# A change to a kernel

A Trainium2 kernel in raw Bass. Each change is traced through the code before it is run; then its result is given, and at the end why.

## The inputs

From the reference program:

~~~python
D_MODEL = 1024
BATCH = 1
SEQ = 512
DEPTH = 2
DEC_BATCH = 8
DEC_SEQ = 8
PAST_LEN = 4096
PAGE_SIZE = 128
N_MIXERS = 2
N_A_LAYERS = (DEPTH + 1) // 2
N_B_LAYERS = DEPTH // 2
HEAD_SIZE = 64
RWKV_HEADS = D_MODEL // HEAD_SIZE
DECAY_LORA = 64
AAA_LORA = 64
GATE_LORA = 128
GN_EPS = 6.4e-4
CONV_WIDTH = 31
LN_EPS = 1e-5
N_KEYS = 128
N_EXPERTS = N_KEYS * N_KEYS
PEER_HEADS = 8
PEER_TOPK = 16
PEER_DQ = 256
PEER_DK_HALF = PEER_DQ // 2
PEER_BLOCK = 128
RMS_EPS = 1e-6
kernel_name = "rwkv7_conformerconv_peer_hybrid_step"
_drawn_inputs = setup_inputs
def setup_inputs(seed: int = 0) -> dict:
    key = jax.random.key(seed)
    ks = iter(jax.random.split(key, 64))
    f32 = jnp.float32
    nrm = lambda shape, scale: jax.random.normal(next(ks), shape, f32) * scale
    D, A, Bn = D_MODEL, N_A_LAYERS, N_B_LAYERS
    H, N = RWKV_HEADS, HEAD_SIZE
    return {
        "x_prompt": nrm((BATCH, SEQ, D), 1.0),
        "x_sample": nrm((DEC_BATCH, DEC_SEQ, D), 1.0),
        "state_wkv": nrm((A, DEC_BATCH, H, N, N), 0.5),
        "state_shift": nrm((A, DEC_BATCH, D), 1.0),
        "state_conv": nrm((Bn, DEC_BATCH, CONV_WIDTH - 1, D), 0.5),
        "rwkv_mu": jax.random.uniform(next(ks), (A, 6, D), f32),
        "rwkv_w_rkv": nrm((A, 3, D, D), D ** -0.5),
        "rwkv_w0": nrm((A, D), 0.5) - 1.0,
        "rwkv_w1": nrm((A, D, DECAY_LORA), D ** -0.5),
        "rwkv_w2": nrm((A, DECAY_LORA, D), 0.5 * DECAY_LORA ** -0.5),
        "rwkv_a0": nrm((A, D), 0.1),
        "rwkv_a1": nrm((A, D, AAA_LORA), D ** -0.5),
        "rwkv_a2": nrm((A, AAA_LORA, D), 0.5 * AAA_LORA ** -0.5),
        "rwkv_g1": nrm((A, D, GATE_LORA), D ** -0.5),
        "rwkv_g2": nrm((A, GATE_LORA, D), GATE_LORA ** -0.5),
        "rwkv_k_k": 0.85 + nrm((A, D), 0.05),
        "rwkv_k_a": 1.0 + nrm((A, D), 0.05),
        "rwkv_r_k": nrm((A, H, N), 0.1),
        "rwkv_ln_w": 1.0 + nrm((A, D), 0.05),
        "rwkv_ln_b": nrm((A, D), 0.01),
        "rwkv_w_o": nrm((A, D, D), D ** -0.5),
        "conv_w_pw1": nrm((Bn, D, 2 * D), D ** -0.5),
        "conv_b_pw1": nrm((Bn, 2 * D), 0.01),
        "conv_w_dw": nrm((Bn, CONV_WIDTH, D), CONV_WIDTH ** -0.5),
        "conv_b_dw": nrm((Bn, D), 0.01),
        "conv_ln_g": 1.0 + nrm((Bn, D), 0.05),
        "conv_ln_b": nrm((Bn, D), 0.01),
        "conv_w_pw2": nrm((Bn, D, D), D ** -0.5),
        "conv_b_pw2": nrm((Bn, D), 0.01),
        "norm_mix": 1.0 + nrm((DEPTH, D), 0.05),
        "norm_ffn": 1.0 + nrm((DEPTH, D), 0.05),
        "peer_w_q": nrm((DEPTH, D, PEER_HEADS * PEER_DQ), D ** -0.5),
        "peer_sub_keys": nrm((DEPTH, PEER_HEADS, 2, N_KEYS, PEER_DK_HALF), PEER_DK_HALF ** -0.5),
        "peer_u": nrm((DEPTH, N_EXPERTS, D), D ** -0.5),
        "peer_v": nrm((DEPTH, N_EXPERTS, D), PEER_HEADS ** -0.5),
        "norm_final": 1.0 + nrm((D,), 0.05),
    }
def setup_inputs(seed=0):
    import zlib
    import numpy as np
    out = dict(_drawn_inputs(seed))
    spreads = {}
    factors = {'rwkv_ln_b': 2.774,
     'conv_b_pw1': 4.516,
     'conv_b_dw': 3.308,
     'conv_ln_b': 4.989,
     'conv_b_pw2': 3.636}
    for name, (base, spread) in spreads.items():
        noise = np.random.default_rng([zlib.crc32(name.encode()), seed]).standard_normal(out[name].shape)
        drawn = base * np.exp(spread * noise) if base else spread * noise
        out[name] = __import__('jax').numpy.asarray(drawn.astype(out[name].dtype))
    for name, factor in factors.items():
        out[name] = (out[name] * factor).astype(out[name].dtype)
    return out
~~~

## The kernel

This version passes the check below. Parts that the changes do not touch are left out, as marked.

~~~python
import concourse.bass as bass
from concourse import mybir
from contextlib import ExitStack
import numpy as np
F32 = mybir.dt.float32
U32 = mybir.dt.uint32
ALU = mybir.AluOpType
ACT = mybir.ActivationFunctionType
AX = mybir.AxisListType
P = 128
D = 1024
C = D // P
T = 512
SB, ST = 8, 8
NS = SB * ST
N = T + NS
HALF = N // 2
NB = T // P
HD = 64
# ... lines 20 to 31 left out
class Steps:
    def __init__(self, sem, names, start=0, a_pass_ahead=False):
        self.sem, self.names, self.next = sem, list(names), 0
        self.start = len(self.names) if a_pass_ahead else start
    def value(self, name, i=0):
        return i * len(self.names) + (self.start + self.names.index(name) + 1)
    def all_before(self, i):
        return i * len(self.names) + self.start
    def before(self, name, i):
        assert self.start == len(self.names)
        return i * len(self.names) + (self.names.index(name) + 1)
    def begin(self, engine):
        assert self.start and self.next == 0
        engine.sem_inc(self.sem, self.start)
    def at(self, name):
        assert self.names[self.next] == name, (name, self.names[self.next])
        self.next = (self.next + 1) % len(self.names)
        return self.sem
class Region:
    def __init__(self, tensor, at=0):
        self.tensor, self.at = tensor, at
    def cut(self, *shape, parts=P, dtype=F32):
        n = int(np.prod(shape))
        view = self.tensor[0:parts, self.at:self.at + n]
        self.at += n
        assert self.at <= self.tensor.shape[1], (self.at, self.tensor.shape)
        if dtype != F32:
            view = view.bitcast(dtype)
        if len(shape) == 2:
            view = view.rearrange("p (a b) -> p a b", b=shape[1])
        if len(shape) == 3:
            view = view.rearrange("p (a b c) -> p a b c", b=shape[1], c=shape[2])
        return view
def halves(view):
    return view.rearrange("p (a b) -> p a b", b=HALF)
def of_banks(psum, bank, parts=slice(0, P)):
# ... lines 68 to 70 left out
def rmsnorm(nc, K, gain, out, store=None, ahead=()):
    n = K.name()
    x_in, constants = K.x_in, K.constants
    act_s = Steps(K.sem(f"{n}_act"), [f"square{c}" for c in range(C)] + ["root"])
    pe_s = Steps(K.sem(f"{n}_pe"), [f"summed{c}" for c in range(C)])
    dve_s = Steps(K.sem(f"{n}_dve"), [f"scaled{c}" for c in range(C)])
# ... lines 77 to 79 left out
    with nc.Block() as block:
        @block.scalar
        def _(act):
# ... lines 83 to 89 left out
            act.activation(halves(root), of_banks(K.ps, 0), ACT.Sqrt,
                                      bias=K.eps[:, 0:1], scale=1.0 / D).then_inc(act_s.at("root"), 1)
# ... lines 92 to 120 left out
    K.x_in, K.constants, K.level_in = [K.sem(f"x_in{j}") for j in range(C // 2)], K.sem("constants_loaded"), K.sem("level_in")
# ... lines 122 to 132 left out
def wkv(nc, K, I, normed, low_in, xm, y_out, hid_wa, hid_g, R, xm_at, wo_done, x_back, low2, prm, low_loaded, prm_loaded, wl):
    f = lambda: R.cut(N)
    r_s, k_s, sg, sq, kk, cum, lprev, kf = f(), f(), f(), f(), f(), f(), f(), f()
    av, v_s, nrm = f(), f(), f()
    dead_at = R.at
    e_pos, e_neg, e_prev, factors = f(), f(), f(), R.cut(4, N)
    at, rt, bt, kt = (factors[:, j, :] for j in range(4))
    ba, rk = lprev, sq
    ln = R.cut(2, 2)
    sc, esc = R.cut(3 * NB + SB), K.esc
    tmp_at = R.at
    ptok = R.cut(3, NB, P)
# ... lines 145 to 147 left out
    XT, XTd = R.cut(2, NB, P), R.cut(2, NB, HD)
    g_at = R.at
    G, RB, RK = (R.cut(2, NB, P) for _ in range(3))
    state = R.cut(P)
# ... lines 152 to 155 left out
    assert Q0.at <= dead_at + 3 * N
    Q3 = Region(K.x.rearrange("p c n -> p (c n)"))
    in_turn = lambda pair, last: [pair[i % 2] for i in range(C - 1)] + [last]
    Z = Region(K.arena, xm_at)
# ... lines 160 to 169 stand in the diff
    low_mu = M.cut(C, P)
    assert M.at <= l_at + 4 * NB * HD and K.low_at >= g_at
    low, shift, new_shift = K.low, K.shift, K.new_shift
    xx = K.x
    rows_ready, shift_stored = K.sem("mix_rows_ready"), K.sem("mix_stored")
    mix_dve = Steps(K.sem("mix_dve"), ["steps"] + [f"{x}{k}" for x in ("key", "receptance", "value", "gate") for k in range(C)])
# ... lines 176 to 181 stand in the diff
        for i in range(C):
            for x in steps:
                n = i + x.startswith("+") - x.startswith("-")
                if 0 <= n < C:
                    names.append(f"{x.lstrip('+-')}.{n}")
        return names + [f"{x[1:]}.{C - 1}" for x in steps if x.startswith("-")]
    pe_s = Steps(K.sem("wkv_pe"), passes("wa0 wa1 n1 n0 g",
                 ["bonus"] + [f"gram_{x}{e}" for x in ("L", "LT", "G", "RB", "RK") for e in range(2)]
                 + [x for l in range(1, LEVELS) for x in (f"y{l}_0", f"y{l}_1",
                                                         {1: "tok_v", 2: "tok_b", 3: "tok_k", LEVELS - 1: "+k0"}.get(l),
                                                         f"dXT{l}_0", f"dXT{l}_1") if x]
                 + "R0 +wa0 +wa1 U0 Y0 S0 R1 +k1 U1 Y1 S1 +r0 R2 U2 Y2 S2 +r1 +n1 +n0 R3 U3 +v0 Y3 S3 mean +v1 +g var".split()))
    act_s = Steps(K.sem("wkv_act"), passes("k0 k1 w0 a0 w1 a1 r0 r1 n1 n0 exps v0 v1 g",
                  ["gram_L0", "gram_L1"]
                  + [x for l in range(1, LEVELS) for x in (f"y{l}_0", f"y{l}_1",
                                                          {1: "tok_v", 2: "tok_b", 3: "tok_k"}.get(l)) if x]
                  + "+k0 R0 +w0 +a0 +w1 +a1 U0 R1 U1 +k1 +exps +r0 R2 U2 +r1 +n1 +n0 R3 U3 +v0 Y +v1 ysq +g sd".split()))
    dve_s = Steps(K.sem("wkv_dve"), passes("logs kf kk rk factors",
                  ["bonus"] + [f"{x}{e}" for x in ("maskLT", "level0_") for e in range(2)]
                  + [f"gram{x}{e}" for x in ("G", "RB", "RK") for e in range(2)]
                  + [f"XT{l}_{e}" for l in range(1, LEVELS - 2) for e in range(2)] + ["-y"]
                  + [f"XT{l}_{e}" for l in (LEVELS - 2, LEVELS - 1) for e in range(2)]
                  + "state0 +logs state1 +kf state2 state3 +kk +rk yc +factors".split()))
    pool_s = Steps(K.sem("wkv_pool"), passes("", ["s_factors", "s_copies"]
                   + [f"co{l}_{e}" for l in range(1, LEVELS - 1) for e in range(2)] + ["XT_sides"]))
    assert NB == 4 and SLEVELS == 3
    ps = K.ps
    Y_AT, D_AT = P, 2 * P
    lev = lambda l, t: K.level[:, 2 * l + t, :]
    of_head = lambda e: slice(HD * e, HD * e + HD)
    of_half = lambda h: slice(h * HALF, (h + 1) * HALF)
    of_prompt = lambda h: slice(h * T // 2, (h + 1) * T // 2)
    K_BANK, R_BANK, N_BANK, V_BANK, WA_BANK = (2, 3), (2, 3), (5, 4), (6, 7), ((4, 5), (6, 7))
    in_two = lambda view: view.rearrange("p (a b) -> p a b", a=2)
    block_half = lambda b, j: slice(b * P + j * HD, b * P + (j + 1) * HD)
    by_block = lambda view: view.rearrange("p (b f) -> p b f", b=NB)
    def later(view, l):
        if len(view.shape) == 3:
            return view.rearrange("p e (g two r) -> p e g two r", two=2, r=2 ** l)[:, :, :, 1, :]
        return view.rearrange("p (g two r) -> p g two r", two=2, r=2 ** l)[:, :, 1, :]
    def packed(view, l):
        if len(view.shape) == 3:
            return view.rearrange("p e (g r) -> p e g r", r=2 ** l)
        return view.rearrange("p (g r) -> p g r", r=2 ** l)
# ... lines 226 to 232 stand in the diff
            yield
        dve.drain()
        tt(y, y, sd[i][:, at], ALU.mult)
        yield
        dve.drain()
        dve.tensor_scalar(y, y, ln[:, i % 2, 0:1], ln[:, i % 2, 1:2], ALU.mult, ALU.add)
        yield
        dve.drain()
        tt(y, y, bon[i][:, at], ALU.add)
        yield
        dve.drain()
        for h in range(2):
            if at.start <= h * T // 2 < at.stop:
                last = tt(y_out[h][:, i, 0:T // 2], yc[i][:, of_prompt(h)], g_s[i][:, of_prompt(h)], ALU.mult)
        if at.stop == T:
            last.then_inc(dve_s.at(f"y.{i}"), 1)
        else:
            last.then_inc(y_half, 1)
        yield
    with nc.Block() as block:
        @block.sync
        def _(sp):
            weight = (1, 0, 2)
            sp.wait_ge(rows_ready, 1)
            sp.dma_start(I["o_shift"], new_shift).then_inc(shift_stored, 16)
            for i in range(C):
                if i < C - 1:
                    for j, name in enumerate(("k1", "r1", "v1")):
# ... lines 261 to 264 left out
                        sp.dma_start(K.w[j], I["w_rkv"][3 * (i + 1) + weight[j]]).then_inc(wl[j], 16)
                    sp.wait_ge(act_s.sem, act_s.value(f"k1.{i}"))
                    sp.wait_ge(dve_s.sem, dve_s.value(f"rk.{i}"))
                    sp.dma_start(prm, I["cpar"][i + 1]).then_inc(prm_loaded, 16)
                    sp.wait_ge(pe_s.sem, pe_s.value(f"g.{i}"))
                    sp.dma_start(low2, I["low2"][i + 1]).then_inc(low_loaded, 16)
                else:
# ... lines 272 to 285 stand in the diff
        def _(pe):
            def project(n, src, j, h, name, bank):
                for k in range(C):
                    last = pe.matmul(ps[:, bank, 0:HALF], K.w[j][:, k, :], src[:, k, of_half(h)], start=k == 0, stop=k == C - 1)
# ... lines 290 to 292 left out
            def norm_sums(n, h):
                pe.matmul(ps[:, N_BANK[h] if n else 2 + h, 0:HALF], K.headones, sq[:, of_half(h)], start=True, stop=True).then_inc(pe_s.at(f"n{h}.{n}"), 1)
# ... lines 295 to 309 left out
                        pe.wait_ge(mix_dve.sem, mix_dve.value("steps"))
# ... lines 311 to 339 left out
            def front(n):
# ... lines 341 to 359 left out
            def gate_terms(n):
                pe.wait_ge(act_s.sem, act_s.value(f"n0.{n}"))
                for h in range(2):
                    last = pe.matmul(ps[:, 4 + h, 0:HALF], low2[:, 1, :], hid_g[:, of_half(h)], start=True, stop=True)
                last.then_inc(pe_s.at(f"g.{n}"), 1)
# ... lines 365 to 373 left out
            def tokens(i, name, src, bank):
                for b in range(NB):
                    last = pe.transpose(ps[:, bank, b * P:(b + 1) * P], src[:, b * P:(b + 1) * P], K.ident)
                last.then_inc(pe_s.at(f"{name}.{i}"), 1)
            def output_so_far():
# ... lines 379 to 386 stand in the diff
                        yield
            first_front()
            gate_terms(0)
            for i in range(C):
                ahead = front(i + 1) if i < C - 1 else output_so_far()
                def fill(count):
                    for _ in range(count):
                        next(ahead, None)
                pe.wait_ge(act_s.sem, act_s.value(f"v1.{i}"))
                pe.wait_ge(dve_s.sem, dve_s.value(f"rk.{i}"))
# ... lines 397 to 403 left out
                bank = {("G", 0): 0, ("G", 1): 1, ("RB", 0): 2, ("RB", 1): 6, ("RK", 0): 3, ("RK", 1): 7}
# ... lines 405 to 418 left out
                for l in range(1, LEVELS):
# ... lines 420 to 442 left out
                    if l == 1:
                        pe.wait_ge(dve_s.sem, dve_s.value(f"gramRB1.{i}"))
                        tokens(i, "tok_v", v_s, 6)
                    if l == 2:
                        pe.wait_ge(dve_s.sem, dve_s.value(f"gramRK1.{i}"))
                        tokens(i, "tok_b", bt, 7)
# ... lines 449 to 456 stand in the diff
                            for e in range(2):
                                for j in range(1 if corner else 2):
                                    q, width = of_head(j ^ e), HD if corner else HD // 2
                                    last = pe.matmul(ps[of_head(j), 4 * g + e, D_AT + b * width:D_AT + (b + 1) * width],
# ... lines 461 to 471 stand in the diff
                    last.then_inc(pe_s.at(f"R{b}.{i}"), 1)
                def rows_U(b):
                    pe.wait_ge(act_s.sem, act_s.value(f"R{b}.{i}"))
                    if b == 0:
# ... lines 476 to 493 stand in the diff
                pe.wait_ge(dve_s.sem, dve_s.value(f"XT{LEVELS - 1}_1.{i}"))
                rows_R(0)
                fill(3)
                rows_U(0)
                fill(3)
                rows_Y_S(0)
                fill(2)
                rows_R(1)
                fill(3)
# ... lines 503 to 541 stand in the diff
                act.wait_ge(pe_s.sem, pe_s.value(f"wa{h}.{n}"))
                w_bank, a_bank = WA_BANK[h] if n else (2, 3)
                act.activation(sg[:, of_half(h)], ps[:, w_bank, 0:HALF], ACT.Sigmoid, bias=prm[:, W0:W0 + 1]).then_inc(act_s.at(f"w{h}.{n}"), 1)
                act.activation(av[:, of_half(h)], ps[:, a_bank, 0:HALF], ACT.Sigmoid, bias=prm[:, A0:A0 + 1]).then_inc(act_s.at(f"a{h}.{n}"), 1)
# ... lines 546 to 562 left out
            def value(n, h):
                if n:
                    act.wait_ge(pe_s.sem, pe_s.value(f"v{h}.{n}"))
                    act.wait_ge(pool_s.sem, pool_s.value(f"s_copies.{n - 1}"))
                else:
                    act.wait_ge(mix_pe.sem, mix_pe.value("value"))
                act.activation(v_s[:, of_half(h)], ps[:, V_BANK[h] if n else h, 0:HALF], ACT.Copy).then_inc(act_s.at(f"v{h}.{n}"), 1)
# ... lines 570 to 579 left out
            for k in range(C):
                for j in range(2):
                    last = act.activation(low_mu[:, k, of_head(j)], low[:, k, of_head(j)], ACT.Copy,
                                          scale=K.par[:, MU0 + 3 + j, k:k + 1])
# ... lines 584 to 605 left out
            def gate_terms(n):
                act.wait_ge(pe_s.sem, pe_s.value(f"g.{n}"))
# ... lines 608 to 614 stand in the diff
                for e, bank in enumerate((6, 7)):
                    act.wait_ge(pe_s.sem, pe_s.value(f"gram_L{e}.{i}"))
                    act.activation(L[:, e], by_block(ps[:, bank, 0:NB * HD]), ACT.Copy)
                    act.activation(L_low[HD:P, e], by_block(ps[HD:P, bank, NB * HD:2 * NB * HD]), ACT.Copy).then_inc(act_s.at(f"gram_L{e}.{i}"), 1)
                for l in range(1, LEVELS):
                    for g in range(2):
# ... lines 621 to 636 stand in the diff
                rows_R(0)
                if more:
# ... lines 639 to 646 stand in the diff
                        exps(n, part)
# ... lines 648 to 655 stand in the diff
                    key_norm(n, 0)
                rows_R(3)
# ... lines 658 to 677 stand in the diff
        def _(dve):
            tt, ts, stt = dve.tensor_tensor, dve.tensor_scalar, dve.scalar_tensor_tensor
            def neighbours():
                dve.wait_ge(low_in, 32)
                hs, xs = (v[:, :, T:N].rearrange("p c (b t) -> p c b t", t=ST) for v in (normed, xx))
# ... lines 683 to 687 left out
                last.then_inc(mix_dve.at("steps"), 1)
# ... lines 689 to 691 left out
            def logs(n):
# ... lines 693 to 719 left out
            def unit_key(n):
                dve.drain()
                stt(out=kk, in0=k_s, scalar=prm[:, K_K:K_K + 1], in1=nrm, op0=ALU.mult, op1=ALU.mult).then_inc(dve_s.at(f"kk.{n}"), 1)
            def bonus_terms(n):
                dve.wait_ge(act_s.sem, act_s.value(f"r1.{n}"))
                stt(out=rk, in0=r_s, scalar=prm[:, R_K:R_K + 1], in1=kf, op0=ALU.mult, op1=ALU.mult).then_inc(dve_s.at(f"rk.{n}"), 1)
            def key_factors(n):
                dve.wait_ge(act_s.sem, act_s.value(f"exps.{n}"))
                if n:
                    dve.wait_ge(pool_s.sem, pool_s.value(f"s_copies.{n - 1}"))
                tt(ba, kk, av, ALU.mult)
                tt(kt, kf, e_neg, ALU.mult)
                dve.drain()
                tt(bt, ba, e_neg, ALU.mult)
# ... lines 734 to 740 stand in the diff
            for k in range(C):
                mix(1, xm[1][:, k, :], k).then_inc(mix_dve.at(f"key{k}"), 1)
# ... lines 743 to 761 left out
            for i in range(C):
                n, more = i + 1, i < C - 1
                behind = last_norm(i - 1) if i else iter(())
# ... lines 765 to 767 left out
                for e in range(2):
                    dve.wait_ge(pe_s.sem, pe_s.value(f"gram_LT{e}.{i}"))
                    tt(XTd[:, e], by_block(ps[:, 4 + e, 0:NB * HD]), unsq(lev(0, 1), 1, NB), ALU.mult).then_inc(dve_s.at(f"maskLT{e}.{i}"), 1)
                dve.drain()
                for e in range(2):
                    tt(XTd[:, e], XTd[:, e], unsq(K.ident2, 1, NB), ALU.add).then_inc(dve_s.at(f"level0_{e}.{i}"), 1)
                banks = {("G", 0): 0, ("G", 1): 1, ("RB", 0): 2, ("RB", 1): 6, ("RK", 0): 3, ("RK", 1): 7}
                for name, dst, mask in (("G", G, K.m_before), ("RB", RB, K.m_upto), ("RK", RK, K.m_upto)):
                    for e in range(2):
                        dve.wait_ge(pe_s.sem, pe_s.value(f"gram_{name}{e}.{i}"))
                        tt(dst[:, e], by_block(ps[:, banks[name, e], :]), unsq(mask, 1, NB), ALU.mult).then_inc(dve_s.at(f"gram{name}{e}.{i}"), 1)
                if i:
                    dve.wait_ge(p_stored, i * 32)
                dve.memset(state, 0.0)
                for l in range(1, LEVELS):
                    for g in range(2):
                        dve.wait_ge(pe_s.sem, pe_s.value(f"dXT{l}_{g}.{i}"))
                        if l < LEVELS - 1:
                            rows = later(XTd[:, :, 2 * g:2 * g + 2].rearrange("p e b f -> p e (b f)"), l)
                            tt(rows, rows, packed(ps[:, 4 * g:4 * g + 2, D_AT:D_AT + HD], l), ALU.add).then_inc(dve_s.at(f"XT{l}_{g}.{i}"), 1)
                        else:
                            dve.tensor_copy(XT[0:HD, :, 2 * g:2 * g + 2, HD:P], ps[0:HD, 4 * g:4 * g + 2, D_AT:D_AT + P].rearrange(
                                "p e (b f) -> p e b f", b=2)).then_inc(dve_s.at(f"XT{l}_{g}.{i}"), 1)
                    if l < LEVELS - 1:
                        next(behind, None)
# ... lines 793 to 811 stand in the diff
                if more:
# ... lines 813 to 816 left out
                if more:
# ... lines 818 to 820 left out
                    bonus_terms(n)
# ... lines 822 to 834 stand in the diff
            pool.wait_ge(K.level_in, 16)
            for i in range(C):
                pool.wait_ge(dve_s.sem, dve_s.value(f"factors.{i}"))
# ... lines 838 to 841 left out
                else:
                    pool.wait_ge(pool_s.sem, pool_s.value(f"XT_sides.{i - 1}"))
# ... lines 844 to 853 left out
                pool.tensor_copy(K.keep[:, i, 5, :], bon[i][:, T:N]).then_inc(pool_s.at(f"s_copies.{i}"), 1)
                for l in range(1, LEVELS - 1):
                    for g in range(2):
# ... lines 857 to 860 left out
                        pool.tensor_tensor(co[l % 2][g], L[:, :, 2 * g:2 * g + 2], unsq(unsq(lev(l, 0), 1, 2), 1, 2),
                                           ALU.mult).then_inc(pool_s.at(f"co{l}_{g}.{i}"), 1)
                pool.wait_ge(dve_s.sem, dve_s.value(f"XT{LEVELS - 2}_1.{i}"))
# ... lines 864 to 870 stand in the diff
    def until(self, row):
        while self.now < row:
            yield
def retrieval_and_conv(nc, K, I, wo_done, wo_part, x_back, last_norm_of_half):
# ... lines 875 to 877 left out
    UNITS, WIDTH, FROM = ((0, 1), (2, 3, 4)), (256, 320), (0, 256)
# ... lines 879 to 888 left out
    R = Region(K.arena)
# ... lines 890 to 913 left out
    root, inv, mean = (R.cut(WIDTH[1]) for _ in range(3))
# ... lines 915 to 994 left out
    ps = K.ps
    BANK = (5, 6)
    def cols(half):
        return slice(FROM[half], FROM[half] + WIDTH[half])
# ... lines 999 to 1021 left out
    with nc.Block() as block:
# ... lines 1023 to 1443 left out
        def _(act):
# ... lines 1445 to 1575 left out
            def conv(n, half, t):
# ... lines 1577 to 1603 left out
                for c in range(C):
                    yield from tick.until(t["ln"] + 14 + c // 2)
                    act.wait_ge(dve_b.sem, dve_b.value(f"{n}.scaled{c}"))
                    act.activation(cv[half][:, c, :], cv[half][:, c, :], ACT.Silu, bias=K.par[:, CLN_B, c:c + 1],
                                   scale=K.par[:, CLN_G, c:c + 1]).then_inc(act_b.at(f"{n}.silu{c}"), 1)
# ... lines 1609 to 1667 left out
        def _(dve):
            tt, ts, stt = dve.tensor_tensor, dve.tensor_scalar, dve.scalar_tensor_tensor
# ... lines 1670 to 1751 left out
            def linear(n, half, at, bias=None):
                for c in range(C):
# ... lines 1754 to 1758 left out
                    add = 0.0 if bias is None else K.par[:, bias, c:c + 1]
# ... lines 1760 to 1935 left out
            def beside(p):
# ... lines 1937 to 1950 left out
                yield from norm(f"m1{x}", half, t["norm"], NMIX1)
# ... lines 1952 to 1958 stand in the diff
                two = slice(2 * j, 2 * j + 2)
                tt(wo_sum[:, two, :], wo_sum[:, two, :], K.x[:, two, cols(0)], ALU.add)
            dve.drain()
# ... lines 1962 to 1968 stand in the diff
            for _ in last_norm_of_half(dve):
                pass
# ... lines 1971 to 2009 left out
        self.eps = sb("eps", [P, 3])
        self.bias_cols = sb("bias_cols", [P, 2])
        self.arena = sb("arena", [P, ARENA])
        keep = Region(self.arena, KEEP_AT)
        self.keep = keep.cut(C, KEPT * NS).rearrange("p c (k t) -> p c k t", t=NS)
        self.esc = keep.cut(C, 3 * NB + SB)
        self.ps = ctx.enter_context(nc.psum_tensor("psum", [P, 8, 512], F32))[:, :, :]
        cut = Region(self.cst)
        self.ident, self.ones, self.headones = cut.cut(P), cut.cut(P), cut.cut(P)
# ... lines 2019 to 2025 left out
    def sem(self, name):
        return self.ctx.enter_context(self.nc.semaphore(name))
# ... lines 2028 to 2034 left out
def build(nc, I):
    with ExitStack() as ctx:
        K = Kernel(nc, ctx)
# ... lines 2038 to 2040 left out
        K.small = K.arena[:, ARENA - 4 * N:ARENA]
        load_constants(nc, K, I)
        wo_done, x_back = K.sem("w_o_done"), [K.sem(f"x_back{j}") for j in range(2)]
        R = Region(K.arena, work)
        low2, prm = R.cut(2, P), R.cut(NPAR)
        low2_loaded, prm_loaded, wl = K.sem("wkv_low_loaded"), K.sem("wkv_prm_loaded"), [K.sem(f"wkv_w{j}") for j in range(3)]
        first = [(low2, I["low2"][0], low2_loaded), (prm, I["cpar"][0], prm_loaded)]
# ... lines 2048 to 2051 left out
        K.low_at = ARENA - 4 * N - C * (2 * P + 2 * SB + 1)
        X = Region(K.arena, K.low_at)
        K.low, K.shift, K.new_shift = X.cut(C, 2 * P), X.cut(C, SB), X.cut(C, 1 + SB)
        low_loaded = K.sem("low1_loaded")
        rmsnorm(nc, K, NMIX0, h, ahead=[(K.low, I["low1"], low_loaded), (K.shift, I["shift"], low_loaded)] + first)
        Y = Region(K.arena, 0)
        wo_part, last_norm_of_half = wkv(nc, K, I, h, low_loaded, xm, [Y.cut(C, T // 2), Y.cut(C, N - T // 2)], hid_wa, hid_g, R, xm_at, wo_done, x_back, low2, prm, low2_loaded, prm_loaded, wl)
# ... lines 2059 to 2078 left out
def kernel(**inputs):
# ... lines 2080 to 2124 left out
    I = {k: nc.dram_tensor(f"in_{k}", v.shape, F32, kind="ExternalInput").ap() for k, v in arrays.items()}
    I |= {k: nc.dram_tensor(f"out_{k}", s, F32, kind="ExternalOutput").ap() for k, s in outs.items()}
# ... lines 2127 to 2139 left out
~~~

## The check

Each version is built for the chip and then run in the instruction-level simulator with its race detector on. The run must end, and the outputs must be finite and agree with the reference within bounds. A version can fail by a data race, a semaphore race, a deadlock, NaN or inf, wrong values, a read of memory that it has not written, or a refusal by the build. The simulator fills memory that was never written with NaN and refuses most reads of bytes that still belong to an earlier tile.

## Change 1, to the kernel above

~~~diff
--- before.py
+++ after.py
@@ -160,10 +160,9 @@
     wo, wo_part = Z.cut(C * C, P), Z.cut(C, T // 2)
     g_s = in_turn([Q3.cut(N) for _ in range(2)], Z.cut(N))
     bon = in_turn([Q3.cut(N) for _ in range(2)], Z.cut(N))
-    y_s = Q3.cut(T)
-    sc_state, s_tmp = [Q3.cut(P) for _ in range(2)], Q3.cut(P)
-    r_tok, u_tok = Q3.cut(P), Q3.cut(P)
-    yc, ysq = ([one] * (C - 1) + [Z.cut(T)] for one in (Q3.cut(T), Q3.cut(T)))
+    but_last = lambda *shape: [Q3.cut(*shape)] * (C - 1) + [Z.cut(*shape)]
+    y_s, sc_state, s_tmp, r_tok, u_tok = but_last(T), but_last(2, P), but_last(P), but_last(P), but_last(P)
+    yc, ysq = but_last(T), but_last(T)
     sd = ysq
     assert Z.at <= xm_at + 3 * C * N
     M = Region(K.arena, tmp_at)
@@ -176,6 +175,8 @@
     mix_pe = Steps(K.sem("mix_pe"), ["hidden", "key", "receptance", "value", "gate"])
     mix_act = Steps(K.sem("mix_act"), ["scaled", "rate", "gate"])
     p_stored, zeroed = (K.sem(f"wkv_{x}") for x in ("p_stored", "zeroed"))
+    pe_first, act_first, dve_first = (K.sem(f"wkv_{x}_first") for x in ("pe", "act", "dve"))
+    WO_BANK = (2, 3, 7, 6)
     wo_loaded, wo_summed, wo_kept, y_half = (K.sem(x) for x in ("w_o_loaded", "w_o_summed", "w_o_kept", "y_half"))
     def passes(front, steps):
         names = [f"{x}.0" for x in front.split()]
@@ -226,7 +227,10 @@
     def norm_of_half(dve, i, at):
         tt, n = dve.tensor_tensor, (at.stop - at.start) // 4
         y = yc[i][:, at]
-        dve.wait_ge(act_s.sem, act_s.value(f"sd.{i}"))
+        if at.stop < T:
+            dve.wait_ge(act_first, 3)
+        else:
+            dve.wait_ge(act_s.sem, act_s.value(f"sd.{i}"))
         for k in range(4):
             quarter = sd[i][:, at.start + k * n:at.start + (k + 1) * n]
             dve.reciprocal(quarter, quarter)
@@ -272,14 +276,14 @@
                     sp.wait_ge(pe_s.sem, pe_s.value(f"v1.{i}"))
                     for c in range(C):
                         sp.dma_start(wo[:, c * C:(c + 1) * C, :], I["w_o"][c]).then_inc(wo_loaded, 16)
+                    sp.wait_ge(dve_s.sem, dve_s.value(f"y.{C - 2}"))
+                    sp.wait_ge(pool_s.sem, pool_s.value(f"s_copies.{C - 1}"))
+                    for j, t in enumerate((slice(0, T // 2), slice(T // 2, N))):
+                        sp.dma_start(K.x[:, :, t], I["x"][:, :, t]).then_inc(x_back[j], 16)
                 sp.wait_ge(dve_s.sem, dve_s.value(f"state{NB - 1}.{i}"))
                 for e in range(2):
                     q = of_head(e)
                     sp.dma_start(I["o_wkv_p"][i, q], state[q, q]).then_inc(p_stored, 16)
-            sp.wait_ge(dve_s.sem, dve_s.value(f"yc.{C - 1}"))
-            sp.wait_ge(pool_s.sem, pool_s.value(f"s_copies.{C - 1}"))
-            for j, t in enumerate((slice(0, T // 2), slice(T // 2, N))):
-                sp.dma_start(K.x[:, :, t], I["x"][:, :, t]).then_inc(x_back[j], 16)
             sp.wait_ge(shift_stored, 16)
             sp.wait_ge(p_stored, C * 32)
         @block.tensor
@@ -379,8 +383,12 @@
                 pe.wait_ge(wo_loaded, 16 * C)
                 pe.wait_ge(dve_s.sem, dve_s.value(f"y.{C - 2}"))
                 for c in range(C):
+                    if c == 4:
+                        pe.wait_ge(act_s.sem, act_s.value(f"tok_b.{C - 1}"))
+                    if c == 6:
+                        pe.wait_ge(act_s.sem, act_s.value(f"tok_k.{C - 1}"))
                     for k in range(C - 1):
-                        last = pe.matmul(ps[:, 4 + c // 2, of_prompt(c % 2)], wo[:, c * C + k, :], y_out[0][:, k, :],
+                        last = pe.matmul(ps[:, WO_BANK[c // 2], of_prompt(c % 2)], wo[:, c * C + k, :], y_out[0][:, k, :],
                                          start=k == 0, stop=k == C - 2)
                         if k == C - 2 and c % 2:
                             last.then_inc(wo_summed, 1)
@@ -449,8 +457,7 @@
                     if l == 3:
                         pe.wait_ge(act_s.sem, act_s.value(f"tok_v.{i}"))
                         tokens(i, "tok_k", kt, 6)
-                    if i < C - 1:
-                        fill((0, 0, 1, 1, 2, 2, 2)[l])
+                    fill((0, 0, 1, 1, 2, 2, 2)[l] if i < C - 1 else 4 if l > 2 else 0)
                     for g in range(2):
                         pe.wait_ge(act_s.sem, act_s.value(f"y{l}_{g}.{i}"))
                         for b in range(2):
@@ -461,11 +468,13 @@
                                                      XY[g][q, e, b * HD:(b + 1) * HD],
                                                      XY[g][q, 1 - e if corner else e, Y_AT + b * width:Y_AT + (b + 1) * width], start=True, stop=True)
                         last.then_inc(pe_s.at(f"dXT{l}_{g}.{i}"), 1)
+                    if i == C - 1:
+                        fill(4 if l > 2 else 0)
                 def rows_R(b):
                     t = slice(b * P, (b + 1) * P)
                     if b:
                         pe.wait_ge(dve_s.sem, dve_s.value(f"state{b - 1}.{i}"))
-                    pe.matmul(ps[:, 0, 0:P], at[:, t], sc_state[b % 2], start=True, stop=False)
+                    pe.matmul(ps[:, 0, 0:P], at[:, t], sc_state[i][:, b % 2, :], start=True, stop=False)
                     for e in range(2):
                         q = of_head(e)
                         last = pe.matmul(ps[:, 0, q], G[:, e, b, :], ptok[:, 2, b, q], start=False, stop=e == 1)
@@ -476,18 +485,18 @@
                         pe.wait_ge(pool_s.sem, pool_s.value(f"XT_sides.{i}"))
                     for e in range(2):
                         q = of_head(e)
-                        last = pe.matmul(ps[:, 0, P + HD * e:P + HD * e + HD], XT[:, e, b, :], r_tok[:, q], start=True, stop=True)
+                        last = pe.matmul(ps[:, 0, P + HD * e:P + HD * e + HD], XT[:, e, b, :], r_tok[i][:, q], start=True, stop=True)
                     last.then_inc(pe_s.at(f"U{b}.{i}"), 1)
                 def rows_Y_S(b):
                     t = slice(b * P, (b + 1) * P)
-                    pe.matmul(ps[:, 1, t], sc_state[b % 2], rt[:, t], start=True, stop=False)
+                    pe.matmul(ps[:, 1, t], sc_state[i][:, b % 2, :], rt[:, t], start=True, stop=False)
                     pe.wait_ge(act_s.sem, act_s.value(f"U{b}.{i}"))
                     for e in range(2):
-                        pe.matmul(ps[of_head(e), 1, t], u_tok[:, of_head(e)], RB[:, e, b, :], start=False, stop=False)
+                        pe.matmul(ps[of_head(e), 1, t], u_tok[i][:, of_head(e)], RB[:, e, b, :], start=False, stop=False)
                     for e in range(2):
                         last = pe.matmul(ps[of_head(e), 1, t], ptok[:, 2, b, of_head(e)], RK[:, e, b, :], start=False, stop=True)
                     last.then_inc(pe_s.at(f"Y{b}.{i}"), 1)
-                    pe.matmul(ps[:, 0, 2 * P:3 * P], ptok[:, 0, b, :], u_tok, start=True, stop=False)
+                    pe.matmul(ps[:, 0, 2 * P:3 * P], ptok[:, 0, b, :], u_tok[i], start=True, stop=False)
                     last = pe.matmul(ps[:, 0, 2 * P:3 * P], ptok[:, 1, b, :], ptok[:, 2, b, :], start=False, stop=True)
                     last.then_inc(pe_s.at(f"S{b}.{i}"), 1)
                 pe.wait_ge(act_s.sem, act_s.value(f"tok_k.{i}"))
@@ -503,39 +512,65 @@
                 rows_U(1)
                 fill(3)
                 rows_Y_S(1)
-                fill(4)
-                rows_R(2)
-                fill(3)
-                rows_U(2)
-                fill(3)
-                rows_Y_S(2)
-                fill(4)
-                rows_R(3)
-                fill(4)
-                rows_U(3)
-                fill(4)
-                rows_Y_S(3)
-                fill(4)
-                pe.wait_ge(act_s.sem, act_s.value(f"Y.{i}"))
-                pe.wait_ge(dve_s.sem, dve_s.value(f"state{NB - 1}.{i}"))
-                for h in range(2):
-                    last = pe.matmul(ps[:, h, 0:T // 2], K.headones, y_s[:, of_prompt(h)], start=True, stop=True)
-                last.then_inc(pe_s.at(f"mean.{i}"), 1)
-                for _ in ahead:
-                    pass
                 if i < C - 1:
-                    gate_terms(i + 1)
-                pe.wait_ge(act_s.sem, act_s.value(f"ysq.{i}"))
-                for h in range(2):
-                    last = pe.matmul(ps[:, h, 0:T // 2], K.headones, ysq[i][:, of_prompt(h)], start=True, stop=True)
-                last.then_inc(pe_s.at(f"var.{i}"), 1)
+                    fill(4)
+                    rows_R(2)
+                    fill(3)
+                    rows_U(2)
+                    fill(3)
+                    rows_Y_S(2)
+                    fill(4)
+                    rows_R(3)
+                    fill(4)
+                    rows_U(3)
+                    fill(4)
+                    rows_Y_S(3)
+                    fill(4)
+                    pe.wait_ge(act_s.sem, act_s.value(f"Y.{i}"))
+                    pe.wait_ge(dve_s.sem, dve_s.value(f"state{NB - 1}.{i}"))
+                    for h in range(2):
+                        last = pe.matmul(ps[:, h, 0:T // 2], K.headones, y_s[i][:, of_prompt(h)], start=True, stop=True)
+                    last.then_inc(pe_s.at(f"mean.{i}"), 1)
+                    for _ in ahead:
+                        pass
+                    if i < C - 1:
+                        gate_terms(i + 1)
+                    pe.wait_ge(act_s.sem, act_s.value(f"ysq.{i}"))
+                    for h in range(2):
+                        last = pe.matmul(ps[:, h, 0:T // 2], K.headones, ysq[i][:, of_prompt(h)], start=True, stop=True)
+                    last.then_inc(pe_s.at(f"var.{i}"), 1)
+            first, second = of_prompt(0), of_prompt(1)
+            def output_rest(some):
+                for c in some:
+                    if c % 2 == 0:
+                        pe.wait_ge(wo_kept, c // 2 + 1)
+                    last = pe.matmul(ps[:, WO_BANK[c // 2], of_prompt(c % 2)], wo[:, c * C + C - 1, :], y_out[0][:, C - 1, :],
+                                     start=True, stop=True)
+                    if c % 2:
+                        last.then_inc(wo_done, 1)
+            fill(2)
+            pe.wait_ge(act_first, 1)
+            pe.matmul(ps[:, 4, first], K.headones, y_s[i][:, first], start=True, stop=True).then_inc(pe_first, 1)
+            rows_R(2)
+            fill(2)
+            pe.wait_ge(act_first, 2)
+            pe.matmul(ps[:, 4, first], K.headones, ysq[i][:, first], start=True, stop=True).then_inc(pe_first, 1)
+            rows_U(2)
+            fill(3)
+            rows_Y_S(2)
+            fill(2)
+            rows_R(3)
+            for _ in ahead:
+                pass
+            rows_U(3)
+            rows_Y_S(3)
             pe.wait_ge(y_half, 1)
-            for c in range(C):
-                if c % 2 == 0:
-                    pe.wait_ge(wo_kept, c // 2 + 1)
-                last = pe.matmul(ps[:, 4 + c // 2, of_prompt(c % 2)], wo[:, c * C + C - 1, :], y_out[0][:, C - 1, :], start=True, stop=True)
-                if c % 2:
-                    last.then_inc(wo_done, 1)
+            output_rest(range(0, 4))
+            pe.wait_ge(act_s.sem, act_s.value(f"Y.{i}"))
+            pe.matmul(ps[:, 5, first], K.headones, y_s[i][:, second], start=True, stop=True).then_inc(pe_s.at(f"mean.{i}"), 1)
+            output_rest(range(4, C))
+            pe.wait_ge(act_s.sem, act_s.value(f"ysq.{i}"))
+            pe.matmul(ps[:, 5, first], K.headones, ysq[i][:, second], start=True, stop=True).then_inc(pe_s.at(f"var.{i}"), 1)
         @block.scalar
         def _(act):
             def decay_and_rate(n, h):
@@ -608,7 +643,7 @@
                 act.activation(halves(g_s[n]), of_banks(ps, 4), ACT.Copy).then_inc(act_s.at(f"g.{n}"), 1)
             def keep_sums(j):
                 act.wait_ge(wo_summed, j + 1)
-                act.activation(wo_part[:, 2 * j:2 * j + 2, :], in_two(ps[:, 4 + j, :]), ACT.Copy).then_inc(wo_kept, 1)
+                act.activation(wo_part[:, 2 * j:2 * j + 2, :], in_two(ps[:, WO_BANK[j], :]), ACT.Copy).then_inc(wo_kept, 1)
             gate_terms(0)
             for i in range(C):
                 n, more = i + 1, i < C - 1
@@ -621,16 +656,18 @@
                         act.wait_ge(pe_s.sem, pe_s.value(f"y{l}_{g}.{i}"))
                         f = slice(0, P + HD if l < LEVELS - 1 else 2 * P)
                         act.activation(XY[g][:, :, f], ps[:, 4 * g:4 * g + 2, f], ACT.Copy).then_inc(act_s.at(f"y{l}_{g}.{i}"), 1)
+                    if l == 5 and not more:
+                        keep_sums(0)
                     if l <= 3:
                         j, bank, name = ((2, 6, "tok_v"), (0, 7, "tok_b"), (1, 6, "tok_k"))[l - 1]
                         act.wait_ge(pe_s.sem, pe_s.value(f"{name}.{i}"))
                         act.activation(ptok[:, j], by_block(ps[:, bank, :]), ACT.Copy).then_inc(act_s.at(f"{name}.{i}"), 1)
                 def rows_R(b):
                     act.wait_ge(pe_s.sem, pe_s.value(f"R{b}.{i}"))
-                    act.activation(r_tok, ps[:, 0, 0:P], ACT.Copy).then_inc(act_s.at(f"R{b}.{i}"), 1)
+                    act.activation(r_tok[i], ps[:, 0, 0:P], ACT.Copy).then_inc(act_s.at(f"R{b}.{i}"), 1)
                 def rows_U(b):
                     act.wait_ge(pe_s.sem, pe_s.value(f"U{b}.{i}"))
-                    act.activation(u_tok, ps[:, 0, P:2 * P], ACT.Copy).then_inc(act_s.at(f"U{b}.{i}"), 1)
+                    act.activation(u_tok[i], ps[:, 0, P:2 * P], ACT.Copy).then_inc(act_s.at(f"U{b}.{i}"), 1)
                 if more:
                     act.wait_ge(prm_loaded, n * 16 + 16)
                     key(n, 0)
@@ -639,8 +676,31 @@
                     decay_and_rate(n, 0)
                     decay_and_rate(n, 1)
                 rows_U(0)
+                if not more:
+                    keep_sums(1)
                 rows_R(1)
                 rows_U(1)
+                if not more:
+                    first, second = of_prompt(0), of_prompt(1)
+                    act.wait_ge(pe_s.sem, pe_s.value(f"Y1.{i}"))
+                    act.activation(y_s[i][:, first], ps[:, 1, first], ACT.Copy).then_inc(act_first, 1)
+                    rows_R(2)
+                    act.wait_ge(dve_first, 1)
+                    act.activation(ysq[i][:, first], yc[i][:, first], ACT.Square).then_inc(act_first, 1)
+                    rows_U(2)
+                    act.wait_ge(pe_first, 2)
+                    act.activation(sd[i][:, first], ps[:, 4, first], ACT.Sqrt, bias=K.eps[:, 1:2], scale=1.0 / HD).then_inc(act_first, 1)
+                    keep_sums(2)
+                    rows_R(3)
+                    rows_U(3)
+                    keep_sums(3)
+                    act.wait_ge(pe_s.sem, pe_s.value(f"Y3.{i}"))
+                    act.activation(y_s[i][:, second], ps[:, 1, second], ACT.Copy).then_inc(act_s.at(f"Y.{i}"), 1)
+                    act.wait_ge(dve_s.sem, dve_s.value(f"yc.{i}"))
+                    act.activation(ysq[i][:, second], yc[i][:, second], ACT.Square).then_inc(act_s.at(f"ysq.{i}"), 1)
+                    act.wait_ge(pe_s.sem, pe_s.value(f"var.{i}"))
+                    act.activation(sd[i][:, second], ps[:, 5, first], ACT.Sqrt, bias=K.eps[:, 1:2], scale=1.0 / HD).then_inc(act_s.at(f"sd.{i}"), 1)
+                    break
                 if more:
                     key(n, 1)
                     for part in range(3):
@@ -648,8 +708,6 @@
                     receptance(n, 0)
                 rows_R(2)
                 rows_U(2)
-                if not more:
-                    keep_sums(0)
                 if more:
                     receptance(n, 1)
                     key_norm(n, 1)
@@ -658,20 +716,14 @@
                 rows_U(3)
                 if more:
                     value(n, 0)
-                else:
-                    keep_sums(1)
                 act.wait_ge(pe_s.sem, pe_s.value(f"Y{NB - 1}.{i}"))
-                act.activation(y_s, ps[:, 1, :], ACT.Copy).then_inc(act_s.at(f"Y.{i}"), 1)
+                act.activation(y_s[i], ps[:, 1, :], ACT.Copy).then_inc(act_s.at(f"Y.{i}"), 1)
                 if more:
                     value(n, 1)
-                else:
-                    keep_sums(2)
                 act.wait_ge(dve_s.sem, dve_s.value(f"yc.{i}"))
                 act.activation(ysq[i], yc[i], ACT.Square).then_inc(act_s.at(f"ysq.{i}"), 1)
                 if more:
                     gate_terms(n)
-                else:
-                    keep_sums(3)
                 act.wait_ge(pe_s.sem, pe_s.value(f"var.{i}"))
                 act.activation(in_two(sd[i]), ps[:, 0:2, 0:T // 2], ACT.Sqrt, bias=K.eps[:, 1:2], scale=1.0 / HD).then_inc(act_s.at(f"sd.{i}"), 1)
         @block.vector
@@ -734,7 +786,7 @@
             def make_factors(n):
                 stt(out=at, in0=kk, scalar=-1.0, in1=e_prev, op0=ALU.mult, op1=ALU.mult)
                 tt(rt, r_s, e_pos, ALU.mult)
-                dve.memset(sc_state[0], 0.0).then_inc(dve_s.at(f"factors.{n}"), 1)
+                dve.memset(sc_state[n][:, 0, :], 0.0).then_inc(dve_s.at(f"factors.{n}"), 1)
             def last_norm(i):
                 yield from norm_of_half(dve, i, slice(0, T))
             neighbours()
@@ -793,19 +845,21 @@
                         next(behind, None)
                 def update_state(b):
                     dve.wait_ge(pe_s.sem, pe_s.value(f"S{b}.{i}"))
-                    stt(out=s_tmp, in0=ps[:, 0, 2 * P:3 * P], scalar=esc[:, i, 2 * NB + b:2 * NB + b + 1], in1=K.headones,
+                    stt(out=s_tmp[i], in0=ps[:, 0, 2 * P:3 * P], scalar=esc[:, i, 2 * NB + b:2 * NB + b + 1], in1=K.headones,
                         op0=ALU.mult, op1=ALU.mult)
                     dve.drain()
-                    last = stt(out=state, in0=state, scalar=esc[:, i, NB + b:NB + b + 1], in1=s_tmp,
+                    last = stt(out=state, in0=state, scalar=esc[:, i, NB + b:NB + b + 1], in1=s_tmp[i],
                                op0=ALU.mult, op1=ALU.add)
                     if b < NB - 1:
                         dve.drain()
-                        last = ts(sc_state[(b + 1) % 2], state, esc[:, i, b + 1:b + 2], None, ALU.mult)
+                        last = ts(sc_state[i][:, (b + 1) % 2, :], state, esc[:, i, b + 1:b + 2], None, ALU.mult)
                     last.then_inc(dve_s.at(f"state{b}.{i}"), 1)
                 update_state(0)
                 if more:
                     logs(n)
                 update_state(1)
+                if not more:
+                    break
                 if more:
                     rated_key(n)
                 update_state(2)
@@ -822,13 +876,24 @@
                     dve.drain()
                     key_factors(n)
                 dve.wait_ge(pe_s.sem, pe_s.value(f"mean.{i}"))
-                stt(out=in_two(yc[i]), in0=ps[:, 0:2, 0:T // 2], scalar=-1.0 / HD, in1=in_two(y_s),
+                stt(out=in_two(yc[i]), in0=ps[:, 0:2, 0:T // 2], scalar=-1.0 / HD, in1=in_two(y_s[i]),
                     op0=ALU.mult, op1=ALU.add).then_inc(dve_s.at(f"yc.{i}"), 1)
                 if more:
                     make_factors(n)
             dve.drain()
-            for _ in norm_of_half(dve, C - 1, of_prompt(0)):
+            def centred(bank, t):
+                return stt(out=yc[i][:, t], in0=ps[:, bank, of_prompt(0)], scalar=-1.0 / HD, in1=y_s[i][:, t], op0=ALU.mult, op1=ALU.add)
+            dve.wait_ge(pe_first, 1)
+            centred(4, of_prompt(0)).then_inc(dve_first, 1)
+            first_norm = norm_of_half(dve, i, of_prompt(0))
+            for _ in range(4):
+                next(first_norm)
+            update_state(2)
+            for _ in first_norm:
                 pass
+            update_state(3)
+            dve.wait_ge(pe_s.sem, pe_s.value(f"mean.{i}"))
+            centred(5, of_prompt(1)).then_inc(dve_s.at(f"yc.{i}"), 1)
         @block.gpsimd
         def _(pool):
             pool.memset(XT, 0.0).then_inc(zeroed, 1)
@@ -864,7 +929,7 @@
                 for j in range(2):
                     last = pool.tensor_copy(XT[of_head(j), :, :, of_head(j)], XTd[of_head(j)])
                 last.then_inc(pool_s.at(f"XT_sides.{i}"), 1)
-    return (wo_part, wo_kept), lambda dve: norm_of_half(dve, C - 1, of_prompt(1))
+    return (wo_part, wo_kept, WO_BANK), lambda dve: norm_of_half(dve, C - 1, of_prompt(1))
 class Tick:
     def __init__(self):
         self.now = -1
@@ -1952,7 +2017,7 @@
                 yield from conv(f"c{x}", half, t)
                 yield from norm(f"n1{x}", half, t["norm2"], NFFN1)
             tick.now = 10 ** 6
-            wo_sum, wo_kept = wo_part
+            wo_sum, wo_kept, wo_bank = wo_part
             dve.wait_ge(x_back[0], 16)
             for j in range(C // 2):
                 dve.wait_ge(wo_kept, j + 1)
@@ -1962,7 +2027,7 @@
             for j in range(C // 2):
                 dve.wait_ge(wo_done, j + 1)
                 two = slice(2 * j, 2 * j + 2)
-                tt(K.x[:, two, cols(0)], wo_sum[:, two, :], ps[:, 4 + j, :].rearrange("p (c t) -> p c t", c=2),
+                tt(K.x[:, two, cols(0)], wo_sum[:, two, :], ps[:, wo_bank[j], :].rearrange("p (c t) -> p c t", c=2),
                    ALU.add).then_inc(dve_b.at(f"wA.into_x{j}"), 1)
             for _ in norm("n0A", 0, 0, NFFN0):
                 pass
~~~

### Trace

1. The hunks in order.
- Buffers: `y_s`, `sc_state`, `s_tmp`, `r_tok`, `u_tok`, `yc`, `ysq` become `but_last` lists, one buffer in Q3 (K.x) for passes 0–6 and one in Z for pass 7.
- New semaphores `pe_first`, `act_first`, `dve_first`, and `WO_BANK = (2, 3, 7, 6)`.
- `norm_of_half` waits `act_first >= 3` for the first half.
- SP: the reload of K.x moves ahead of the state stores and waits `y.6` and `s_copies.7`.
- PE `output_so_far`: banks 2, 3, 7, 6, with waits on `tok_b.7` and `tok_k.7`.
- PE level loop: pass 7 now calls `fill(4)` before and after the dXT matmuls when `l > 2`.
- PE tail: pass 7 leaves the loop body after `rows_Y_S(1)`; two half-norms and `output_rest` follow.
- ACT: `keep_sums` at l == 5, after U0, and inside a last-pass block that ends in `break`.
- DVE: the `sc_state[n]` memset, then a `break` after `update_state(1)` and a tail with `centred`.
- The conv stage reads `wo_bank[j]`.

2. Space. Q3 holds 4·576 + 512 + 256 + 3·128 + 2·512 = 4480 elements against K.x's 8·576 = 4608. Z holds 8192 + 2048 + 1152 + 512 + 256 + 384 + 1024 = 13568 against 3·8·576 = 13824. Both fit, by 128 and 256 elements, and the assert on `Z.at` holds.

3. Early reload of K.x. Could a Q3 buffer still be in use? `y.6` on DVE follows the read of `sd[6]`, `bon[6]` and `g_s[6]`; `sd.6` follows `var.6`, so PE's reads of `sc_state[6]`, `r_tok[6]` and `u_tok[6]` are over. Pass 7 uses the Z copies. The wait `dve_s.value(f"y.{C - 2}")` closes this.

4. First use of the Z copies. `dve.memset(sc_state[n][:, 0, :], 0.0)` for n = 7 runs at the end of pass 6, after `mean.6`. Z lies over the xm buffers; SP waits `v1.7` before it loads `wo` there. PE's list ends "mean +v1 +g var", so v1.7 completes after `mean.6`, and DVE shows no wait on it. The memset starts at Z element 11904, which is 2688 into the third xm buffer: block 4, columns 384 to 511, within half 1. If that buffer feeds the value projection (as the index in `mix(1, xm[1]...)` suggests), a v1.7 matmul may read those bytes unordered. Which k blocks remain after `mean.6` depends on the yields in `front`, left out, as is the xm cut. This stays possible, not proved.

5. PSUM banks for the early output. Banks 2 and 3 held gram_RB0 and gram_RK0, both read by DVE before it could signal `y.6`. The level loop uses `4 * g + e`, that is 0, 1, 4, 5. Bank 7 waits `tok_b.7` and bank 6 waits `tok_k.7`, both ACT's reads. No collision shows here.

6. The moved fill in pass 7. With i = 7, `ahead = output_so_far()`. The expression `(0, 0, 1, 1, 2, 2, 2)[l] if i < C - 1 else 4 if l > 2 else 0` gives 0 at l = 1 and 2, and 4 at l = 3. The first `next` at l = 3 enters the generator. By line numbers its body begins at 379 with `pe.wait_ge(wo_loaded, 16 * C)`, then `pe.wait_ge(dve_s.sem, dve_s.value(f"y.{C - 2}"))`. Both come before any yield, and before the `for g` loop that issues dXT3_0.7.

7. When does DVE signal y.6? The printed dve list has `XT{l}_{e}` for `range(1, LEVELS - 2)`, then `"-y"`, then XT of LEVELS - 2 and LEVELS - 1. This list is not in the diff. LEVELS is on an omitted line, but the printed lines fix it: the tuple indexed by l has seven entries; `later` needs 2·2^l to divide the 64 columns of XTd, so l runs to 5; the last level copies a 64-wide corner, l = 6; and `SLEVELS == 3` goes with 8 tokens as 7 does with 128. So LEVELS = 7 and the order in pass 7 is XT1 to XT4, y.6, XT5, XT6. `Steps.at` asserts that increments are issued in that order, and the earlier version built with it.

8. Could y.6 nevertheless be reached sooner? `last_norm(6)` is advanced by `next(behind, None)` at the end of each DVE level. Its yields are four quarters plus four later ones, so the increment comes on the eighth call; the exact number of earlier calls is hidden, but step 7's order puts the increment after XT4_1.7. The wait value counts every name before y.6, so it also includes XT3 and XT4 of pass 7.

9. The cycle, with engines named. PE at l = 3 waits for y.6. DVE at l = 3 is at `dve.wait_ge(pe_s.sem, pe_s.value(f"dXT{l}_{g}.{i}"))` with l = 3, g = 0, i = 7. PE has not issued dXT3_0.7, because it stands behind its own wait, and no other engine increments `wkv_pe` or `wkv_dve`. The Trainium skill's page on debugging hangs names an unsatisfiable set of dependencies or semaphore waits as a usual kernel-level cause; this is that form. The old code cleared it because the generator was first advanced after `rows_R(0)`, past XT6.

10. Remaining places, briefly. ACT's `keep_sums(0)` at l = 5 needs 14 generator steps, and l = 3 and 4 would give 16; so that count works, if PE could get through l = 3. The tail: `act_first` 1 → `pe_first` 1 → `dve_first` 1 → `act_first` 2 → `pe_first` 2 → `act_first` 3, each waited in turn. `centred` reads bank 4 as its only PSUM tensor input, which VectorE allows. The conv stage reads the bank order through `wo_bank`, matching PE.

11. Weighing. The cycle in step 9 rests on printed waits and holds on every schedule: pass 7 cannot get past level 3. The unordered memset in step 4 would come earlier in time, but rests on left-out lines. Forecast: the run is expected to stop with PE and DVE waiting on each other, with a reported race on the Z buffer as the lesser possibility.

Verdict before the run: it deadlocks (chance of passing: 4 in 100).

### Result

The version failed with a data race.

~~~text
RaceCondition: Single-core race (core 0)
WRITE(arena) without proper synchronization with prior op READ(arena) which is PE instruction #3263, but this WRITE is only synchronized with PE instructions through #3262.
Prior Instruction I-4058 :  PE Matmult out=[dt.float32@psum_set+3584:[[4096, 128], [1, 288]]] in=[dt.float32@arena_set+16727:[[42346, 128], [1, 288]], dt.float32@wbuf_set+2816:[[3456, 128], [1, 128]]] start_tensor_calc=False stop_tensor_calc=False tile_size=(128, 128) tile_position=(0, 0) 
Current Instruction I-6311 : DVE Memset out=[dt.float32@arena_set+16823:[[42346, 128], [1, 128]]] mode=Const constant=0  update:S[wkv_dve]++1
~~~

## Trying a fix

Step 4 found this: DVE Memset I-6311 writes `sc_state[7]` at 16823, inside PE #3263's read of 16727 to 17014; DVE's PE waits reach only #3262. It needs `v1.7` first. Step 9's level-3 wait remains; the fills must start after dXT4_1.7, which `y.6` needs.

~~~diff
--- before.py
+++ after.py
@@ -458,5 +458,5 @@
                         pe.wait_ge(act_s.sem, act_s.value(f"tok_v.{i}"))
                         tokens(i, "tok_k", kt, 6)
-                    fill((0, 0, 1, 1, 2, 2, 2)[l] if i < C - 1 else 4 if l > 2 else 0)
+                    fill((0, 0, 1, 1, 2, 2, 2)[l] if i < C - 1 else 4 if l > 4 else 0)
                     for g in range(2):
                         pe.wait_ge(act_s.sem, act_s.value(f"y{l}_{g}.{i}"))
@@ -470,5 +470,5 @@
                         last.then_inc(pe_s.at(f"dXT{l}_{g}.{i}"), 1)
                     if i == C - 1:
-                        fill(4 if l > 2 else 0)
+                        fill(4 if l > 3 else 0)
                 def rows_R(b):
                     t = slice(b * P, (b + 1) * P)
@@ -787,4 +787,6 @@
                 stt(out=at, in0=kk, scalar=-1.0, in1=e_prev, op0=ALU.mult, op1=ALU.mult)
                 tt(rt, r_s, e_pos, ALU.mult)
+                if n == C - 1:
+                    dve.wait_ge(pe_s.sem, pe_s.value(f"v1.{n}"))
                 dve.memset(sc_state[n][:, 0, :], 0.0).then_inc(dve_s.at(f"factors.{n}"), 1)
             def last_norm(i):
~~~

`v1.7` precedes `var.6` on PE and needs no factors from DVE, so the wait should clear. Starting fills after dXT4 breaks step 9's cycle: 16 steps precede PE's `y6_0` wait, where `keep_sums(0)` needs 14, and 31 precede `rows_U(1)`, where `keep_sums(1)` needs 28. `ahead` is drained before `rows_U(3)`. The remaining risk is an overlap between the longer Z and left-out conv buffers. Chance of passing: 77 in 100.

The patched version passed the check.

The run confirms that the `v1.7` wait orders the memset and that the patched version ends with agreeing outputs; it was not run on a chip. The wait cures the race. Twelve of the 32 early fill steps move later, given up for step 9's hang, which no run showed; the fill hunk alone is unproven. That `v1.7` "needs no factors from DVE" leaned partly on left-out lines of `front`.

## Why change 1 failed

The rule comes from code and message: a write over bytes that another engine still reads must be ordered after that read, by a wait on an increment of the reader that covers it or through another engine that has so waited. Before the change, `sc_state` was cut from Q3, over K.x and not over the xm buffers. A chip can be harmed: the Trainium skill's architecture page calls unsynchronised access to one memory a real hazard, and zeros could enter what is likely the value projection.

The trace in hindsight. Step 4 found the exact bytes and the missing wait, then closed with "This stays possible, not proved". Step 11 set it below the cycle, although it granted that the race "would come earlier in time". The printed order was reason to weigh the race first, although the left-out yields hid whether block 4 was still to be read: `v1.7` follows `mean.6` in the PE list, and DVE takes no wait past `mean.6`.

Steps 6 and 9 hold, and so does the order in step 7. Its bound on l from `later` does not follow from the printed call: the view passed there joins two blocks into 128 columns, which l = 6 would fit too. The seven-entry tuple and the 64-wide corner of the last level still give LEVELS = 7. Step 8's count can be narrowed: two `next(behind, None)` calls per level are printed, and if lines 765 to 767 add none, the eighth ends level 4, which agrees with step 7. PE waits at level 3. That hang is likely, but no run reached it: the first run stopped at the race, and the patched version starts its fills after dXT4_1.7.

To carry over. When a buffer moves onto memory that other work still reads, find its first write, initialising memsets included, and check that it is ordered after the last read. Between two faults, forecast the one met earlier in the run.
